# A change to a kernel

A Trainium2 kernel in raw Bass. Each change is traced through the code before it is run; then its result is given, and at the end why.

## The inputs

From the reference program:

~~~python
D_MODEL = 1024
BATCH = 1
SEQ = 256
DEPTH = 2
MIX_WIDTH = D_MODEL
ATT_WIDTH = MIX_WIDTH // 2
FOURIER_WIDTH = MIX_WIDTH - ATT_WIDTH
N_HEADS = 8
HEAD_DIM = ATT_WIDTH // (2 * N_HEADS)
V_HEAD_DIM = 2 * HEAD_DIM
N_FGROUPS = 4
FGROUP_DIM = FOURIER_WIDTH // N_FGROUPS
IN_COLS = 3 * ATT_WIDTH + FOURIER_WIDTH
D_FF = ((8 * D_MODEL + 3 * 256 - 1) // (3 * 256)) * 256
Q_BLOCK = 128
LN_EPS = 1e-5
SUBLN_EPS = 1e-5
ALPHA = (2.0 * DEPTH) ** 0.25
BETA = (8.0 * DEPTH) ** -0.25
LAMBDA_STD = 0.1
DEPTH_2 = 1
N_ATTN_HEADS = 8
HEAD_DIM_2 = 64
ATTN_WIDTH = N_ATTN_HEADS * HEAD_DIM_2
N_CONV_GROUPS = 8
CONV_GROUP_DIM = 64
CONV_WIDTH = N_CONV_GROUPS * CONV_GROUP_DIM
CONV_KSIZE = 3
D_FF_2 = 2816
N_SUBLAYERS = 3
N_MOD = 3
EPS = 1e-6
FFN_RES_WEIGHT = 0.5
MIX_IN_WIDTH = 3 * CONV_WIDTH + 3 * ATTN_WIDTH + 2 * D_MODEL
_drawn_inputs = setup_inputs
def setup_inputs(seed=0):
    out = dict(first_inputs(seed))
    for name, value in second_inputs(seed + 1).items():
        if name != "x":
            out[name + "_2"] = value
    return out
def setup_inputs(seed=0):
    import zlib
    import numpy as np
    out = dict(_drawn_inputs(seed))
    spreads = {}
    factors = {'ln_in_g': 4.515,
     'ln_in_b': 3.253,
     'lam_params': 4.548,
     'subln_g': 8.0,
     'b_f': 8.0,
     'ln1_g': 3.511,
     'ln1_b': 3.409,
     'ln2_g': 3.604,
     'ln2_b': 3.498,
     'norm1_g_2': 8.0,
     'norm2_g_2': 7.262,
     'b_merge_2': 8.0,
     'norm3_g_2': 64.0,
     'final_g_2': 7.961,
     'w_attn_out_2': 3.144}
    for name, (base, spread) in spreads.items():
        noise = np.random.default_rng([zlib.crc32(name.encode()), seed]).standard_normal(out[name].shape)
        drawn = base * np.exp(spread * noise) if base else spread * noise
        out[name] = __import__('jax').numpy.asarray(drawn.astype(out[name].dtype))
    for name, factor in factors.items():
        out[name] = (out[name] * factor).astype(out[name].dtype)
    return out
~~~

## The kernel

This version passes the check below. Parts that the changes do not touch are left out, as marked.

~~~python
import math
from contextlib import ExitStack
import numpy as np
import concourse.bass as bass
from concourse import mybir
F32 = mybir.dt.float32
F32R = mybir.dt.float32r
ALU = mybir.AluOpType
ACT = mybir.ActivationFunctionType
AX_X = mybir.AxisListType.X
P = 128
S = 256
D = 1024
KT = D // P
DEPTH = 2
# ... lines 16 to 18 left out
VD = 64
# ... lines 20 to 22 left out
SLOTS = 3
CH = 2048
LAYER_CHUNKS = 8 + 4 + 3 * FT
# ... lines 26 to 30 left out
MODS = 3 * KT
SHIFT_SCALE = 2 * KT
HALF = 512
# ... lines 34 to 37 left out
LN1_G, LN1_B, LN2_G, LN2_B, B_F, SUBLN, ONE_MINUS_LI, LAM_INIT, LAM_ROWS = 0, 8, 16, 24, 32, 36, 37, 38, 39
LAYER_COLS = LAM_ROWS + 4 * HD
LNI_G, LNI_B, C_COL, B_ADA, NORM_G, B_MERGE, CONV_W = 0, 8, 16, 24, 96, 120, 136
COMMON_COLS = CONV_W + 12
IDENT, TRI, ONES, MASK, DFT_S, DFT_C, DIST, Q_SCALE = 0, 128, 256, 384, 768, 1024, 1280, 1792
CONST_COLS = Q_SCALE + 4
LN_ROWS, GATE_ROWS, FINAL_ROW = 0, 10, 13
WORK = 10888
COS = S // 2 + 1
HUGE = 3.0e38
V0, V1, Q0, K0, Q1, K1, U0, U1, O0, G0 = 0, 1, 2, 3, 4, 5, 6, 7, 8, 12
def fused_blocks(nc, x, stream, ada, w_f, layer_params, common_params, rows, consts32, out):
    with ExitStack() as ctx:
        def sb(name, shape, dt=F32):
            return ctx.enter_context(nc.sbuf_tensor(name, shape, dt))
        def sem(name):
            return ctx.enter_context(nc.semaphore(name))
# ... lines 55 to 60 left out
        gate_rows = sb("gate_rows", [P, 3, D])
        x_full = sb("x_full", [P, 4, S])
        x_parts = sb("x_parts", [P, KT, 2, S], F32R)
        x_hi, x_lo = x_parts[:, :, 0, :], x_parts[:, :, 1, :]
# ... lines 65 to 71 left out
        lp = [sb(f"lp{l}", [P, LAYER_COLS]) for l in range(DEPTH)]
        cp = sb("cp", [P, COMMON_COLS])
        c_act = sb("c_act", [P, KT])
        mods = sb("mods", [P, 72])
        gains = sb("gains", [P, 3, KT])
# ... lines 77 to 83 left out
        def view(n, **dims):
            at = used[0]
# ... lines 86 to 106 left out
        gate_sums = work[:, used[0]:used[0] + D]
# ... lines 108 to 132 left out
        ident = c32[:, IDENT:IDENT + P]
# ... lines 134 to 154 left out
        banks = ctx.enter_context(nc.psum_tensor("bank", [P, 8, 512], F32))
        B = [banks[:, i, :] for i in range(8)]
        GATE, UP = banks[:, 0:2, :], banks[:, 2:4, :]
        RES = B[4:8]
        SCORES = B[4:8]
        XT = B[2:6]
        raw_landed = [sem(f"raw_landed{i}") for i in range(SLOTS)]
        hi_ready = sem("hi_ready")
        lo_ready = sem("lo_ready")
        chunk_done = sem("chunk_done")
        consts_landed = sem("consts_landed")
        ident_landed = sem("ident_landed")
        common_landed = sem("common_landed")
# ... lines 168 to 174 left out
        gate_rows_landed = sem("gate_rows_landed")
# ... lines 176 to 185 left out
        mods_step = sem("mods_step")
# ... lines 187 to 198 left out
        y_ready = sem("y_ready")
        z_ready = sem("z_ready")
# ... lines 201 to 206 stand in the diff
        h_ready = sem("h_ready")
        gate_rest_kept = sem("gate_rest_kept")
# ... lines 209 to 275 left out
        def back(n):
            return n if n < 2 * DEPTH else n - 1
# ... lines 278 to 282 left out
        CASTS = KT - 2
# ... lines 284 to 288 left out
        LT = LAYER_CHUNKS // SLOTS
# ... lines 290 to 316 left out
        def _(pool):
# ... lines 318 to 322 left out
            def load_gain_rows(n):
                for a in range(2):
                    pool.dma_start(gain_rows[:, a, :], rows[LN_ROWS + 2 * n + a:LN_ROWS + 2 * n + a + 1, :]
                                   .broadcast_to([P, D])).then_inc(gain_rows_landed, 16)
            def residual_stream(n, chunks):
                pool.wait_ge(gain_rows_landed, 32 * n + 32)
                pool.wait_ge(x_ready, 8 * n + 8)
                pool.wait_ge(lo_ready, chunks)
                pool.wait_ge(z_ready, Z_MADE[n + 1])
                pool.wait_ge(first_z_ready, 2 * n + 2)
                for b in range(4):
                    cols = slice(b % 2 * HALF, (b % 2 + 1) * HALF)
                    nc.gpsimd.tensor_tensor(h[:, b // 2, cols], z[:, b // 2, cols], gain_rows[:, 0, cols], ALU.mult)\
                        .then_inc(h_scaled, 1)
                for b in range(4):
                    cols = slice(b % 2 * HALF, (b % 2 + 1) * HALF)
                    pool.wait_ge(h_scaled, 4 * n + b + 1)
                    nc.gpsimd.tensor_tensor(h[:, b // 2, cols], h[:, b // 2, cols], gain_rows[:, 1, cols], ALU.add)\
                        .then_inc(h_ready, 1)
                pool.wait_ge(h_ready, 4 * n + 4)
# ... lines 343 to 353 left out
                        .then_inc(ada_landed, 16)
            nc.gpsimd.memset(neg_half, -0.5).then_inc(neg_half_ready, 1)
            nc.gpsimd.memset(ones_r[:, :].bitcast(F32), 1.0).then_inc(ones_ready, 1)
# ... lines 357 to 370 stand in the diff
                residual_stream(2 * l + 1, 3 * LT * l + G0 + 3)
                load_gain_rows(2 * l + 2)
                ada_tiles(l)
# ... lines 374 to 379 left out
            pool.dma_start(gain_rows[:, 0, :], rows[FINAL_ROW:FINAL_ROW + 1, :].broadcast_to([P, D]))\
# ... lines 381 to 385 left out
        def _(pe):
# ... lines 387 to 395 left out
            def projection(t, j, bank, xh, xl, ks=range(KT), order=tuple(range(KT)), natural=False, before=None):
                if ks[0] == 0:
                    pe.wait_ge(lo_ready, 3 * t + (j + 1))
                wh, wl = chunk(w_hi, j % SLOTS, KT), chunk(w_lo, j % SLOTS, KT)
                for i in ks:
# ... lines 401 to 408 left out
                        else:
                            last = passes(bank[:, n * S:(n + 1) * S], wh[:, k, cols], wl[:, k, cols], xh[:, k, :],
                                          xl[:, k, :], False, i == 0 and n == 0, i == KT - 1)
# ... lines 412 to 419 stand in the diff
                pe.wait_ge(x_ready, 8 * back(n) + k + 1)
            def split_projection(t, j, pair):
                pe.wait_ge(lo_ready, 3 * t + (j + 1))
                wh, wl = chunk(w_hi, j % SLOTS, KT), chunk(w_lo, j % SLOTS, KT)
                for k in range(KT):
                    for n in range(2):
                        cols = slice(n * P, (n + 1) * P)
                        nc.tensor.matmul(pair[:, n, :], wh[:, k, cols], x_parts[:, k, :, :].rearrange("p a n -> p (a n)"),
                                         start=k == 0, stop=False, skip_group_check=True)
                        last = nc.tensor.matmul(pair[:, n, 0:S], wl[:, k, cols], x_hi[:, k, :], start=False,
                                                stop=k == KT - 1, skip_group_check=True)
                last.then_inc(chunk_done, 1)
            def entry_projection(t, j, pair, n_in):
                pe.wait_ge(lo_ready, 3 * t + (j + 1))
                wh, wl = chunk(w_hi, j % SLOTS, KT), chunk(w_lo, j % SLOTS, KT)
                for k in range(KT):
                    high_row(n_in, k)
                    for part in (wh, wl):
                        for n in range(2):
                            nc.tensor.matmul(pair[:, n, 0:S], part[:, k, n * P:(n + 1) * P], x_hi[:, k, :],
                                             start=k == 0 and part is wh, stop=False, skip_group_check=True)
                    low_row(n_in, k)
                    for n in range(2):
                        last = nc.tensor.matmul(pair[:, n, S:2 * S], wh[:, k, n * P:(n + 1) * P], x_lo[:, k, :],
                                                start=False, stop=k == KT - 1, skip_group_check=True)
                last.then_inc(chunk_done, 1)
            def second_projection(t, j, pair):
# ... lines 447 to 454 left out
                for k in range(KT):
                    for n in range(2):
                        last = nc.tensor.matmul(pair[:, n, 0:S], wl[:, k, n * P:(n + 1) * P], x_hi[:, k, :],
                                                start=False, stop=k == KT - 1, skip_group_check=True)
                last.then_inc(chunk_done, 1)
            def token_projection(t, j, banks, c, n):
# ... lines 461 to 465 left out
                for i in range(4):
# ... lines 467 to 472 left out
                    for m in range(2):
                        nc.tensor.matmul(banks[m][:, :], x_hi[:, k, m * P:(m + 1) * P], wh[:, i, :], start=k == 0,
                                         stop=False, skip_group_check=True)
                    low_row(n, k)
                    for m in range(2):
                        nc.tensor.matmul(banks[m][:, :], x_lo[:, k, m * P:(m + 1) * P], wh[:, i, :], start=False,
# ... lines 479 to 483 left out
                for i in range(4):
# ... lines 485 to 487 left out
                    for m in range(2):
                        last = nc.tensor.matmul(banks[m][:, :], x_hi[:, k, m * P:(m + 1) * P], wl[:, i, :],
                                                start=False, stop=k == KT - 1, skip_group_check=True)
                last.then_inc(chunk_done, 1)
            def to_residual(t, j, source, first, before=lambda k: None, rows=range(2), banks=range(4), stop=False,
                            say=False):
                xh, xl, tiles = source
                pe.wait_ge(lo_ready, 3 * t + (j + 1))
                wh, wl = chunk(w_hi, j % SLOTS, 2), chunk(w_lo, j % SLOTS, 2)
                for i in rows:
# ... lines 498 to 504 left out
                if rows[-1] == 1 and banks[-1] == 3 or say:
# ... lines 506 to 513 left out
            def transposes(n):
                for b in range(4) if n in FIRST_Z else (0, 2, 1, 3):
# ... lines 516 to 522 left out
                    for k in range(4 * c, 4 * c + 4):
                        if m == 1 and k in (0, 2, 4):
                            pe.wait_ge(z_ready, made + k // 2 + 1)
                        last = nc.tensor.transpose(XT[k // 2][:, k % 2 * S + m * P:k % 2 * S + (m + 1) * P],
                                                   z[:, m, k * P:(k + 1) * P], ident)
                        if m == 1 and k % 2 == 1:
                            last.then_inc(transposed, 1)
            def ffn_down(t, j, step, first=False):
                pe.wait_ge(hid_ready, step + 1)
                to_residual(t, j, (hid_hi, hid_lo, (0, 1)), first)
            def last_downs(t, j, step):
                pe.wait_ge(hid_ready, step + 1)
                last_to_residual(t, j, ((hid_hi, hid_lo, (0, 1)), (hid_hi2, hid_lo2, (0, 1))),
                                 between=lambda: pe.wait_ge(hid_ready, step + 2))
            def ffn(t, j, f, n_in, with_ada):
# ... lines 538 to 542 left out
                entry_projection(t, j, GATE, n_in)
# ... lines 544 to 553 left out
            def sum_gates(f, pair, free=lambda c: None):
                for c in range(2):
                    free(c)
                    at = SHIFT_SCALE * P + c * HALF
                    nc.tensor.matmul(pair[c][:, :], ones, ada_acc[:, at:at + HALF], start=True, stop=True)\
# ... lines 559 to 573 left out
            for l in range(DEPTH):
                t = LT * l
# ... lines 576 to 596 left out
                def values(h):
                    pe.wait_ge(aT_ready, 8 * l + (h + 1))
                    bank = B[2 + h // 4]
                    for m in range(2):
                        at = m * S + h % 4 * VD
# ... lines 602 to 617 left out
                def fourier_features(f):
                    pe.wait_ge(folded_ready, 4 * l + 2 * f + 2)
                    for g in (2 * f, 2 * f + 1):
                        for c in range(2):
                            at = (2 * (g % 2) + c) * P
# ... lines 623 to 626 left out
                def fourier_tokens(f):
# ... lines 628 to 631 left out
                    for g in range(2):
                        for table, c, n in ((dft_cos, 0, COS), (dft_sin, 1, S - COS)):
                            at, of = g * S + c * COS, (2 * g + c) * P
# ... lines 635 to 649 left out
                def mixed_row(i, tile, banks=range(4)):
                    to_residual(t, O0 + i, (mix_hi, mix_lo, (tile - tile % 2, tile - tile % 2 + 1)), i == 0,
                                mixed_tile, rows=(tile % 2,), banks=banks)
# ... lines 653 to 775 left out
            for j in range(2, 20):
# ... lines 777 to 779 left out
                elif 6 <= j < 12:
                    pe.wait_ge(proj_evac, EV + j - 1)
                elif 12 <= j < 14:
                    pe.wait_ge(cx_evac, j - 11)
                elif j >= 14:
                    pe.wait_ge(proj_evac, EV + j - 3)
                if j < 6 or j >= 13:
                    projection(t, j, bank, x_hi, x_lo)
                    continue
                c = j - 6
                projection(t, j, bank, x_hi, x_lo, ks=range(0, 4))
# ... lines 791 to 796 left out
                projection(t, j, bank, x_hi, x_lo, ks=range(4, 8))
# ... lines 798 to 819 left out
            for i in range(2):
                to_residual(t, 24 + i, (x_hi, x_lo, (2 * i, 2 * i + 1)), i == 0, merged)
            last_to_residual(t, 26, ((x_hi, x_lo, (4, 5)), (x_hi, x_lo, (6, 7))), merged)
# ... lines 823 to 827 left out
        def _(act):
            def split(t, j, first=False):
                act.wait_ge(raw_landed[j % SLOTS], landed(t, j))
                if not first:
                    act.wait_ge(chunk_done, 3 * t + (j - 2))
                nc.scalar.activation(w_hi[j % SLOTS][:, :], raw[j % SLOTS][:, :], ACT.Copy).then_inc(hi_ready, 1)
# ... lines 834 to 845 stand in the diff
                    act.wait_ge(offset_ready, n + 1)
                else:
                    act.wait_ge(inv_root_ready, half_of(n, 0) + 1)
                for b in range(2):
                    cols = slice(b * HALF, (b + 1) * HALF)
                    if n < 4:
                        if n > 0:
                            act.wait_ge(summed, 4 * (n - 1) + b + 1)
                        nc.scalar.activation(z[:, 0, cols], h[:, 0, cols], ACT.Identity, bias=offset,
                                             scale=inv_root[:, 0:1]).then_inc(first_z_ready, 1)
                    else:
                        act.wait_ge(squares_done, b + 1)
                        nc.scalar.activation(z[:, 0, cols], h[:, 0, cols], ACT.Copy, scale=inv_root[:, 0:1])\
                            .then_inc(first_z_ready, 1)
            def sums_of_squares(n, banks=range(4)):
                for b in banks:
# ... lines 862 to 866 left out
                    nc.scalar.activation(z[:, b // 2, cols], h[:, b // 2, cols], ACT.Square, scale=D ** -0.5,
# ... lines 868 to 934 left out
            act.dma_start(cp[:, :], common_params).then_inc(common_landed, 16)
            act.wait_ge(common_landed, 16)
            nc.scalar.activation(c_act[:, :], cp[:, C_COL:C_COL + KT], ACT.Silu).then_inc(c_act_ready, 1)
# ... lines 938 to 940 left out
            for l in range(DEPTH):
# ... lines 942 to 951 left out
                def keep_query(j):
                    act.wait_ge(chunk_done, 3 * t + (j + 1))
                    for n in range(2):
                        k, bank = (n, B[2]) if j == Q0 else (n + 2, B[0])
                        last = nc.scalar.activation(qT[:, k, :], bank[:, n * S:(n + 1) * S], ACT.Copy,
                                                    scale=c32[:, Q_SCALE + k:Q_SCALE + k + 1])
# ... lines 958 to 999 left out
                def mix_attention(f):
                    act.wait_ge(onT_done, 2 * l + (f + 1))
                    nc.scalar.activation(mix_hi[:, 2 * f:2 * f + 2, :],
                                         B[2 + f][:, :].rearrange("p (e n) -> p e n", e=2), ACT.Copy,
                                         scale=subg).then_inc(mix_a_hi, 1)
# ... lines 1005 to 1088 left out
            act.wait_ge(mods_step, 1)
# ... lines 1090 to 1095 left out
            act.wait_ge(mods_step, 2)
# ... lines 1097 to 1099 left out
            for j in range(6):
# ... lines 1101 to 1108 left out
                if j % 2 == 0:
                    out, scale = qT[:, j - 2:j, :], VD ** -0.5
                else:
                    out, scale = kT[:, j - 3:j - 1, :], 1.0
                nc.scalar.activation(out, bank, ACT.Copy, scale=scale).then_inc(proj_evac, 1)
                split(t, j + 3)
            def log1p_exp(h):
# ... lines 1116 to 1121 left out
                nc.scalar.activation(buf, buf, ACT.Exp, scale=-1.0).then_inc(soft_step, 1)
                act.wait_ge(soft_step, 3 * h + 2)
                nc.scalar.activation(buf, buf, ACT.Ln, bias=1.0).then_inc(soft_step, 1)
# ... lines 1125 to 1161 left out
            for j in range(12, 20):
                act.wait_ge(chunk_done, 3 * t + j + 1)
                for n in range(2):
                    tile = 2 * (j % 4) + n
                    which = (j - 12) // 4
                    last = nc.scalar.activation((sig_a, sig_b)[which][:, tile, :], B[j % 2][:, n * S:(n + 1) * S],
                                                ACT.Sigmoid,
                                                bias=cp[:, B_MERGE + 8 * which + tile:B_MERGE + 8 * which + tile + 1])
# ... lines 1170 to 1189 left out
            act.wait_ge(mods_step, 3)
# ... lines 1191 to 1195 left out
        def _(dve):
            def split(t, j):
                dve.wait_ge(hi_ready, 3 * t + (j + 1))
                nc.vector.tensor_tensor(w_lo[j % SLOTS][:, :], raw[j % SLOTS][:, :],
                                        w_hi[j % SLOTS][:, :].bitcast(F32), ALU.subtract).then_inc(lo_ready, 1)
# ... lines 1201 to 1216 left out
            def layer_stats(n, b):
                m = b // 2
                nc.vector.bn_stats(bn[:, b, :], tile_of(h, b)).then_inc(bn_done, 1)
                if b % 2 == 1:
# ... lines 1221 to 1224 left out
                    nc.vector.tensor_scalar(spread[:, m:m + 1], moments[:, m, 1:2], LN_EPS, None, ALU.add)\
                        .then_inc(spread_ready, 1)
            def layer_residual(n, chunks, banks=range(4)):
                dve.wait_ge(h_ready, 4 * n)
                for b in banks:
                    bank_summed(n, b, chunks)
                    nc.vector.scalar_tensor_tensor(tile_of(h, b), tile_of(h, b), ALPHA, RES[b][:, :], ALU.mult,
                                                   ALU.add).then_inc(summed, 1)
# ... lines 1233 to 1236 left out
            def first_offset(n):
                dve.wait_ge(inv_root_ready, 2 * n + 1)
                nc.vector.scalar_tensor_tensor(offset, moments[:, 0, 0:1], -1.0, inv_root[:, 0:1], ALU.mult, ALU.mult)\
                    .then_inc(offset_ready, 1)
            def layer_scaled(n):
                dve.wait_ge(inv_root_ready, 2 * n + 2)
                for b, start, stop in LAST_Z:
                    nc.vector.tensor_scalar(piece_of(z, b, start, stop), piece_of(h, b, start, stop), moments[:, 1, 0:1],
                                            inv_root[:, 1:2], ALU.subtract, ALU.mult).then_inc(z_ready, 1)
            def gated_residual(n, chunks):
                i = n - 6
                for b in range(4):
                    bank_summed(n, b, chunks)
                    nc.vector.scalar_tensor_tensor(tile_of(z, b), RES[b][:, :], 1.0 if i == 1 else 0.5,
                                                   gate_rows[:, i, b % 2 * HALF:(b % 2 + 1) * HALF], ALU.mult,
                                                   ALU.mult).then_inc(gated, 1)
                    dve.wait_ge(gated, 4 * i + b + 1)
                    nc.vector.tensor_tensor(tile_of(h, b), tile_of(h, b), tile_of(z, b), ALU.add).then_inc(summed, 1)
                    if b == 2:
                        sum_of_squares(n, 0)
            def sum_of_squares(n, m):
                dve.wait_ge(squares_done, 4 * (n - 5) + 2 * m + 2)
                nc.vector.tensor_scalar(spread[:, m:m + 1], squares[:, 2 * m:2 * m + 1], squares[:, 2 * m + 1:2 * m + 2],
                                        RMS_EPS, ALU.add, ALU.add).then_inc(spread_ready, 1)
            def rms_scaled(n, m):
                dve.wait_ge(inv_root_ready, half_of(n, m) + 1)
                for b, start, stop in LAST_Z if m == 1 else ((0, 0, HALF), (1, 0, HALF)):
                    nc.vector.tensor_scalar(piece_of(z, b, start, stop), piece_of(h, b, start, stop),
                                            inv_root[:, m:m + 1], None, ALU.mult).then_inc(z_ready, 1)
            def rms_norm(n, t, j):
# ... lines 1267 to 1269 left out
                    rms_scaled(n, 0)
                sum_of_squares(n, 1)
# ... lines 1272 to 1288 stand in the diff
                                        cp[:, B_ADA + MODS * f:B_ADA + MODS * f + SHIFT_SCALE], ALU.add)\
                    .then_inc(ada_kept, 1)
                dve.wait_ge(ada_kept, f + 1)
                nc.vector.scalar_tensor_tensor(gains[:, f, :], mods[:, MODS * f + KT:MODS * f + 2 * KT], 1.0,
                                               cp[:, NORM_G + KT * f:NORM_G + KT * f + KT], ALU.add, ALU.mult)\
                    .then_inc(mods_step, 1)
            def keep_gates(f):
                dve.wait_ge(gate_rows_landed, 48)
                for c in range(2):
                    dve.wait_ge(gate_sums_kept, 2 * f + c + 1)
                    row = gate_rows[:, f, c * HALF:(c + 1) * HALF]
                    nc.vector.tensor_tensor(row, gate_sums[:, c * HALF:(c + 1) * HALF], row, ALU.add)\
                        .then_inc(gates_kept, 1)
            def ffn(t, j, f, with_ada, final=False):
                def gate_summed(n):
                    dve.wait_ge(gate_rest_kept, n + 1)
                    rest = gate_rest.rearrange("p (a n) -> p a n", a=2)
                    nc.vector.tensor_tensor(rest, GATE[:, :, 0:S], rest, ALU.add).then_inc(gate_ready, 1)
                def after_up(n, first=False):
                    dve.wait_ge(up_rest_kept, n + 1)
                    rest = up_sum.rearrange("p (a n) -> p a n", a=2)
                    nc.vector.tensor_tensor(rest, UP[:, :, 0:S], rest, ALU.add).then_inc(up_ready, 1)
# ... lines 1311 to 1314 left out
                    nc.vector.tensor_tensor(hidden, gate_act, up_sum, ALU.mult).then_inc(hidden_ready, 1)
                def hidden_lo(n, hi=hid_hi, lo=hid_lo):
                    dve.wait_ge(hidden_ready, n + 1)
                    dve.wait_ge(hid_hi_ready, n + 1)
                    nc.vector.tensor_tensor(lo[:, :, :].rearrange("p k n -> p (k n)"), hidden,
                                            hi[:, :, :].rearrange("p k n -> p (k n)").bitcast(F32), ALU.subtract)\
                        .then_inc(hid_ready, 1)
                def ada_tile(i):
# ... lines 1323 to 1325 left out
                    nc.vector.tensor_scalar(acc, ada_raw[:, 0, :], c_act[:, 0:1], None, ALU.mult).then_inc(ada_step, 1)
                    for k in range(1, KT):
                        dve.wait_ge(ada_step, KT * a + k)
                        nc.vector.scalar_tensor_tensor(acc, ada_raw[:, k, :], c_act[:, k:k + 1], acc, ALU.mult,
                                                       ALU.add).then_inc(ada_step, 1)
# ... lines 1331 to 1368 left out
                if b == 2:
                    first_offset(0)
            for l in range(DEPTH):
# ... lines 1372 to 1378 stand in the diff
                    dve.wait_ge(hi_ready, 1)
                    nc.vector.tensor_tensor(w_lo[0][:, CH // 2:], raw[0][:, CH // 2:],
                                            w_hi[0][:, CH // 2:].bitcast(F32), ALU.subtract).then_inc(lo_ready, 1)
                    input_split(0, range(KT // 2, KT))
# ... lines 1383 to 1389 stand in the diff
                split(t, 3)
                dve.wait_ge(common_landed, 16)
                dve.wait_ge(c_act_ready, 1)
                dve.wait_ge(params_landed, 16 * DEPTH)
                lam_rows = lp[l][:, LAM_ROWS:LAM_ROWS + 4 * HD]
                nc.vector.tensor_tensor(lam_prod, lam_rows[:, 0:2 * HD], lam_rows[:, 2 * HD:4 * HD], ALU.mult)\
# ... lines 1396 to 1399 left out
                nc.vector.tensor_scalar(subg, lp[l][:, SUBLN:SUBLN + 1], lp[l][:, ONE_MINUS_LI:ONE_MINUS_LI + 1],
                                        math.sqrt(VD), ALU.mult, ALU.mult)
                def add_bias(h):
                    for c in range(2):
# ... lines 1404 to 1407 left out
                        for m in range(2):
                            last = nc.vector.tensor_tensor_reduce(
                                out=probs[:, h % 3, c, m, :], in0=SCORES[u][:, m * S:(m + 1) * S], in1=dist[:, m, :],
                                scale=2.0 ** -(h + 1), scalar=HUGE, op0=ALU.add, op1=ALU.min,
                                accum_out=neg_max[:, h % 3, c, m:m + 1])
                        last.then_inc(biased, 1)
                def combine(h):
# ... lines 1415 to 1417 left out
                    nc.vector.scalar_tensor_tensor(ratios, sums[:, h, 0, :], neg_lam, inv_sums, ALU.mult, ALU.mult)\
                        .then_inc(ratios_ready, 1)
                    dve.wait_ge(ratios_ready, 8 * l + h + 1)
                    for m in range(2):
                        nc.vector.scalar_tensor_tensor(probs[:, h % 3, 0, m, :], probs[:, h % 3, 1, m, :],
                                                       ratios[:, m:m + 1], probs[:, h % 3, 0, m, :], ALU.mult,
                                                       ALU.add).then_inc(a_ready, 1)
                def fold(f):
# ... lines 1426 to 1428 left out
                    for c, op in ((0, ALU.add), (1, ALU.subtract)):
                        nc.vector.tensor_tensor(folded[:, c, g, :], u_s[:, g, 1:P + 1], u_s[:, g, S - 1:P - 1:-1], op)\
                            .then_inc(folded_ready, 1)
                def bias_columns():
                    dve.wait_ge(first_done, l + 1)
                    nc.vector.scalar_tensor_tensor(y_bias, B[2][:, 0:GROUPS], S ** -0.5, lp[l][:, B_F:B_F + GROUPS],
                                                   ALU.mult, ALU.add).then_inc(y_bias_ready, 1)
                def unfold(g):
                    bank, at = B[2] if g < 2 else B[0], g % 2 * S
                    y, bias = y_full[:, g % 2, :], y_bias[:, g:g + 1]
# ... lines 1439 to 1442 left out
                    nc.vector.tensor_scalar(y[:, 0:COS:P], cosines[:, g, 0:COS:P], bias, None, ALU.add)
# ... lines 1444 to 1449 left out
                def mix_fourier(g):
                    dve.wait_ge(mix_f_hi, 4 * l + (g + 1))
                    nc.vector.tensor_tensor(mix_lo[:, 4 + g, :], y_full[:, g % 2, :], mix_hi[:, 4 + g, :].bitcast(F32),
                                            ALU.subtract).then_inc(mix_f_ready, 1)
                def head_variance(f):
                    at = 4 * l + 2 * f
# ... lines 1456 to 1462 left out
                    dve.wait_ge(head_step, at + 2)
                    nc.vector.tensor_tensor(head_var[:, f, :], head_ms[:, f, :], head_eps[:, f, :], ALU.add)\
                        .then_inc(head_var_ready, 1)
                def head_scaled(f):
                    dve.wait_ge(head_rstd_ready, 2 * l + f + 1)
                    nc.vector.tensor_tensor(on_s[:, f, :, :].rearrange("p m (h n) -> p (m h) n", n=VD),
                                            B[2 + f][:, :].rearrange("p (a n) -> p a n", n=VD),
                                            head_rstd[:, f, :].unsqueeze(2).broadcast_to([P, 8, VD]), ALU.mult)\
                        .then_inc(on_ready, 1)
                def mix_attention(f):
                    dve.wait_ge(mix_a_hi, 2 * l + (f + 1))
                    nc.vector.scalar_tensor_tensor(mix_lo[:, 2 * f:2 * f + 2, :],
                                                   B[2 + f][:, :].rearrange("p (e n) -> p e n", e=2), subg,
                                                   mix_hi[:, 2 * f:2 * f + 2, :].bitcast(F32), ALU.mult,
                                                   ALU.subtract).then_inc(mix_a_ready, 1)
                dve.wait_ge(lam_exp_ready, l + 1)
                nc.vector.tensor_scalar(neg_lam, lam_exp[:, 1:2], lam_exp[:, 0:1], lp[l][:, LAM_INIT:LAM_INIT + 1],
                                        ALU.subtract, ALU.subtract).then_inc(neg_lam_ready, 1)
# ... lines 1481 to 1520 left out
                mix_fourier(2)
                mix_fourier(3)
# ... lines 1523 to 1529 stand in the diff
                if l + 1 < DEPTH:
                    layer_residual(2 * l + 2, LAYER_CHUNKS * (l + 1))
            def last_rows(m):
                for b in (2 * m, 2 * m + 1):
                    nc.vector.scalar_tensor_tensor(tile_of(z, b), tile_of(h, b), moments[:, m, 0:1],
                                                   gain_rows[:, 0, b % 2 * HALF:(b % 2 + 1) * HALF], ALU.subtract,
                                                   ALU.mult).then_inc(y_ready, 1)
                dve.wait_ge(inv_root_ready, half_of(4, m) + 1)
                for b in (2 * m, 2 * m + 1):
                    dve.wait_ge(y_ready, b + 1)
                    nc.vector.scalar_tensor_tensor(tile_of(h, b), tile_of(z, b), inv_root[:, m:m + 1],
                                                   gain_rows[:, 1, b % 2 * HALF:(b % 2 + 1) * HALF], ALU.mult,
                                                   ALU.add).then_inc(h_ready, 1)
# ... lines 1543 to 1545 left out
            last_rows(0)
            layer_residual(4, LAYER_CHUNKS * DEPTH, (2,))
            sum_of_squares(5, 0)
# ... lines 1549 to 1561 stand in the diff
            split(t, 2)
            split(t, 3)
            dve.wait_ge(consts_landed, 16)
# ... lines 1565 to 1573 left out
            def softplus(h):
# ... lines 1575 to 1577 left out
                nc.vector.scalar_tensor_tensor(soft[h % 3], log_a[:, h % 4, :], 0.0, remain[:, h % 2, :], ALU.max,
                                               ALU.add).then_inc(soft_raw, 1)
            def log_sigmoid(h):
                nc.vector.scalar_tensor_tensor(log_a[:, h % 4, :], log_a[:, h % 4, :], 0.0, remain[:, h % 2, :],
                                               ALU.min, ALU.subtract).then_inc(log_sig_ready, 1)
            def soft_low(h):
                dve.wait_ge(soft_hi_ready, h + 1)
                nc.vector.tensor_tensor(soft_lo[h % 2], soft[h % 3], soft_hi[h % 2].bitcast(F32), ALU.subtract)\
                    .then_inc(soft_ready, 1)
            def subtract_remainder(h):
                dve.wait_ge(rem_done, h + 1)
                dve.wait_ge(log_sig_ready, h + 1)
                nc.vector.tensor_tensor(log_a[:, h % 4, :], log_a[:, h % 4, :], B[4 + h % 2][:, 0:384],
                                        ALU.subtract).then_inc(log_a_ready, 1)
            def heads_lo(p):
                dve.wait_ge(o2_hi, p + 1)
                nc.vector.tensor_tensor(mix_lo[:, p, :], B[6 + p % 2][:, 0:S], mix_hi[:, p, :].bitcast(F32),
                                        ALU.subtract).then_inc(o2_ready, 1)
            def conv(i):
                dve.wait_ge(chunk_done, 3 * t + 11 + i)
                dve.wait_ge(proj_evac, 8 * DEPTH + 10)
                nc.vector.tensor_tensor(vpad[:, 2 * i:2 * i + 2, 2:S + 2],
                                        B[i][:, :].rearrange("p (m n) -> p m n", m=2), gate_c[:, 2 * i:2 * i + 2, :],
                                        ALU.mult).then_inc(cx_evac, 1)
                dve.wait_ge(cx_evac, i + 1)
                dve.wait_ge(pads_ready, 1)
                for n in (2 * i, 2 * i + 1):
                    y = conv_y[:, n, :]
                    tap = [cp[:, CONV_W + 4 * w + n:CONV_W + 4 * w + n + 1] for w in range(3)]
                    nc.vector.tensor_scalar(y, vpad[:, n, 0:S], tap[0], None, ALU.mult).then_inc(conv_step, 1)
                    for w in (1, 2):
                        dve.wait_ge(conv_step, 4 * n + w)
                        nc.vector.scalar_tensor_tensor(y, vpad[:, n, w:w + S], tap[w], y, ALU.mult, ALU.add)\
                            .then_inc(conv_step, 1)
                    dve.wait_ge(conv_step, 4 * n + 3)
                    nc.vector.tensor_tensor(y, y, gate_b[:, n, :], ALU.mult).then_inc(conv_step, 1)
# ... lines 1614 to 1633 left out
            for n in range(4):
                dve.wait_ge(conv_hi, n + 1)
                nc.vector.tensor_tensor(mix_lo[:, 4 + n, :], conv_y[:, n, :], mix_hi[:, 4 + n, :].bitcast(F32),
                                        ALU.subtract).then_inc(conv_ready, 1)
            for j in range(12, 20):
                split(t, j + 3)
            for j, banks in ((20, B[2:4]), (21, B[4:6])):
                dve.wait_ge(chunk_done, 3 * t + j + 1)
                dve.wait_ge(proj_evac, 8 * DEPTH + 18)
                for q in range(2):
                    p = 2 * (j - 20) + q
                    nc.vector.tensor_tensor(branch[:, 2 * p:2 * p + 2, :],
                                            banks[q][:, :].rearrange("p (m n) -> p m n", m=2),
                                            sig_a[:, 2 * p:2 * p + 2, :], ALU.mult).then_inc(branch_a, 1)
                split(t, j + 3)
            for j, banks in ((22, B[6:8]), (23, B[0:2])):
                dve.wait_ge(chunk_done, 3 * t + j + 1)
                for q in range(2):
                    p = 2 * (j - 22) + q
                    nc.vector.tensor_tensor(sig_b[:, 2 * p:2 * p + 2, :],
                                            banks[q][:, :].rearrange("p (m n) -> p m n", m=2),
                                            sig_b[:, 2 * p:2 * p + 2, :], ALU.mult).then_inc(branch_b, 1)
                for q in range(2):
# ... lines 1657 to 1659 left out
                    nc.vector.tensor_tensor(branch[:, 2 * p:2 * p + 2, :], branch[:, 2 * p:2 * p + 2, :],
                                            sig_b[:, 2 * p:2 * p + 2, :], ALU.add).then_inc(merged_done, 1)
                for q in range(2):
# ... lines 1663 to 1665 left out
                    nc.vector.tensor_tensor(x_lo[:, 2 * p:2 * p + 2, :], branch[:, 2 * p:2 * p + 2, :],
                                            x_hi[:, 2 * p:2 * p + 2, :].bitcast(F32), ALU.subtract)\
                        .then_inc(merged_ready, 1)
                split(t, j + 3)
            split(t, 27)
# ... lines 1671 to 1677 stand in the diff
            gated_residual(8, N_CHUNKS)
            dve.wait_ge(final_row_landed, 16)
            def out_tile(b):
                m = b // 2
                dve.wait_ge(inv_root_ready, 2 * 8 + m + 1)
                nc.vector.scalar_tensor_tensor(tile_of(z, b), tile_of(h, b), inv_root[:, m:m + 1],
                                               gain_rows[:, 0, b % 2 * HALF:(b % 2 + 1) * HALF], ALU.mult,
                                               ALU.mult).then_inc(out_ready, 1)
# ... lines 1686 to 1693 left out
def _ffn_chunks(w_gu, w_down):
    gate, up, down = _tiles(w_gu[:, :FF], KT, 256), _tiles(w_gu[:, FF:], KT, 256), _tiles(w_down, 2, D)
# ... lines 1696 to 1725 left out
def kernel(**inputs):
# ... lines 1727 to 1748 left out
    for l in range(DEPTH):
        lam_init = 0.8 - 0.6 * math.exp(-0.3 * l)
        rows = a["lam_params"][l]
        for at, v in ((LN1_G, a["ln1_g"][l]), (LN1_B, a["ln1_b"][l]), (LN2_G, a["ln2_g"][l]),
                      (LN2_B, a["ln2_b"][l]), (B_F, a["b_f"][l])):
# ... lines 1754 to 1761 left out
    rows = [a["ln_in_g"], a["ln_in_b"]]
# ... lines 1763 to 1782 left out
~~~

## The check

Each version is built for the chip and then run in the instruction-level simulator with its race detector on. The run must end, and the outputs must be finite and agree with the reference within bounds. A version can fail by a data race, a semaphore race, a deadlock, NaN or inf, wrong values, a read of memory that it has not written, or a refusal by the build. The simulator fills memory that was never written with NaN and refuses most reads of bytes that still belong to an earlier tile.

## Change 1, to the kernel above

~~~diff
--- before.py
+++ after.py
@@ -201,6 +201,8 @@
         transposed = sem("transposed")
         x_full_ready = sem("x_full_ready")
         x_hi_ready = sem("x_hi_ready")
+        first_hi_ready = sem("first_hi_ready")
+        first_full_ready = sem("first_full_ready")
         last_hi_ready = sem("last_hi_ready")
         x_ready = sem("x_ready")
         h_scaled = sem("h_scaled")
@@ -357,14 +359,15 @@
             pool.wait_ge(neg_half_ready, 1)
             inverse_root(0)
             pool.wait_ge(raw_landed[1], 16)
+            load_gain_rows(0)
             for l in range(DEPTH):
                 pool.dma_start(lp[l][:, :], layer_params[l]).then_inc(params_landed, 16)
-            load_gain_rows(0)
-            for i in range(3):
-                pool.dma_start(gate_rows[:, i, :], rows[GATE_ROWS + i:GATE_ROWS + i + 1, :].broadcast_to([P, D]))\
-                    .then_inc(gate_rows_landed, 16)
             for l in range(DEPTH):
-                residual_stream(2 * l, 3 * LT * l + 4)
+                residual_stream(2 * l, 3 * LT * l + (4 if l > 0 else 3))
+                if l == 0:
+                    for i in range(3):
+                        pool.dma_start(gate_rows[:, i, :], rows[GATE_ROWS + i:GATE_ROWS + i + 1, :]
+                                       .broadcast_to([P, D])).then_inc(gate_rows_landed, 16)
                 load_gain_rows(2 * l + 1)
                 head_roots(l)
                 inverse_root(2 * l + 1)
@@ -412,8 +415,10 @@
                 if ks[-1] == KT - 1:
                     last.then_inc(chunk_done, 1)
             def high_row(n, k):
-                if k < CASTS:
-                    pe.wait_ge(x_hi_ready, CASTS * back(n) + k + 1)
+                if k == 0:
+                    pe.wait_ge(first_hi_ready, back(n) + 1)
+                elif k < CASTS:
+                    pe.wait_ge(x_hi_ready, (CASTS - 1) * back(n) + k)
                 else:
                     pe.wait_ge(last_hi_ready, (KT - CASTS) * back(n) + k - CASTS + 1)
             def low_row(n, k):
@@ -834,12 +839,17 @@
             def input_full(n, gain, shift, ks=range(KT)):
                 for k in ks:
                     act.wait_ge(transposed, 4 * back(n) + k // 2 + 1)
+                    source = XT[k // 2][:, k % 2 * S:(k % 2 + 1) * S]
+                    if k == 0:
+                        nc.scalar.activation(x_hi[:, 0, :], source, ACT.Identity, bias=shift(0), scale=gain(0))\
+                            .then_inc(first_hi_ready, 1)
+                        continue
                     if k >= 4:
                         act.wait_ge(x_ready, 8 * back(n) + k - 3)
-                    nc.scalar.activation(x_full[:, k % 4, :], XT[k // 2][:, k % 2 * S:(k % 2 + 1) * S], ACT.Identity,
-                                         bias=shift(k), scale=gain(k)).then_inc(x_full_ready, 1)
+                    nc.scalar.activation(x_full[:, k % 4, :], source, ACT.Identity, bias=shift(k), scale=gain(k))\
+                        .then_inc(x_full_ready, 1)
                     if k >= CASTS:
-                        act.wait_ge(x_full_ready, 8 * back(n) + k + 1)
+                        act.wait_ge(x_full_ready, 7 * back(n) + k)
                         nc.scalar.activation(x_hi[:, k, :], x_full[:, k % 4, :], ACT.Copy).then_inc(last_hi_ready, 1)
             def first_scaled(n):
                 if n < 4:
@@ -1272,17 +1282,29 @@
                 rms_scaled(n, 1)
                 if n < 7:
                     keep_shifts(n - 4)
-            def input_split(n, ks=range(KT)):
+            def first_row(n, gain, shift):
+                dve.wait_ge(transposed, 4 * back(n) + 1)
+                if n > 0:
+                    dve.wait_ge(x_ready, 8 * back(n))
+                nc.vector.tensor_scalar(x_full[:, 0, :], XT[0][:, 0:S], gain, shift, ALU.mult, ALU.add)\
+                    .then_inc(first_full_ready, 1)
+                dve.wait_ge(first_full_ready, back(n) + 1)
+                dve.wait_ge(first_hi_ready, back(n) + 1)
+                nc.vector.tensor_tensor(x_lo[:, 0, :], x_full[:, 0, :], x_hi[:, 0, :].bitcast(F32), ALU.subtract)\
+                    .then_inc(x_ready, 1)
+            def input_split(n, ks):
                 for k in ks:
-                    at = 8 * back(n) + k + 1
-                    dve.wait_ge(x_full_ready, at)
+                    dve.wait_ge(x_full_ready, 7 * back(n) + k)
                     if k < CASTS:
                         nc.vector.tensor_copy(x_hi[:, k, :], x_full[:, k % 4, :]).then_inc(x_hi_ready, 1)
-                        dve.wait_ge(x_hi_ready, CASTS * back(n) + k + 1)
+                        dve.wait_ge(x_hi_ready, (CASTS - 1) * back(n) + k)
                     else:
                         dve.wait_ge(last_hi_ready, (KT - CASTS) * back(n) + k - CASTS + 1)
                     nc.vector.tensor_tensor(x_lo[:, k, :], x_full[:, k % 4, :], x_hi[:, k, :].bitcast(F32),
                                             ALU.subtract).then_inc(x_ready, 1)
+            def modulation_column(i):
+                dve.wait_ge(mods_step, i + 1)
+                return gains[:, i, 0:1], mods[:, MODS * i:MODS * i + 1]
             def keep_shifts(f):
                 dve.wait_ge(shifts_reduced, f + 1)
                 nc.vector.tensor_tensor(mods[:, MODS * f:MODS * f + SHIFT_SCALE], B[1][:, 0:SHIFT_SCALE],
@@ -1372,7 +1394,9 @@
                 t = LT * l
                 layer_scaled(2 * l)
                 if l == 0:
-                    input_split(0, range(0, KT // 2))
+                    dve.wait_ge(common_landed, 16)
+                    first_row(0, cp[:, LNI_G:LNI_G + 1], cp[:, LNI_B:LNI_B + 1])
+                    input_split(0, range(1, KT // 2))
                     dve.wait_ge(first_half_hi, 2)
                     nc.vector.tensor_tensor(w_lo[0][:, 0:CH // 2], raw[0][:, 0:CH // 2],
                                             w_hi[0][:, 0:CH // 2].bitcast(F32), ALU.subtract).then_inc(first_half_lo, 1)
@@ -1383,7 +1407,8 @@
                     split(t, 1)
                 else:
                     keep_shifts(l - 1)
-                    input_split(2 * l, range(0, KT // 2))
+                    first_row(2 * l, lp[l - 1][:, LN2_G:LN2_G + 1], lp[l - 1][:, LN2_B:LN2_B + 1])
+                    input_split(2 * l, range(1, KT // 2))
                     split(t, 1)
                     input_split(2 * l, range(KT // 2, KT))
                 split(t, 2)
@@ -1523,7 +1548,8 @@
                 split(t, 12)
                 layer_residual(2 * l + 1, LAYER_CHUNKS * l + O0 + 4)
                 layer_scaled(2 * l + 1)
-                input_split(2 * l + 1)
+                first_row(2 * l + 1, lp[l][:, LN1_G:LN1_G + 1], lp[l][:, LN1_B:LN1_B + 1])
+                input_split(2 * l + 1, range(1, KT))
                 split(t, 13)
                 split(t, 14)
                 ffn(t, G0, l, True)
@@ -1549,13 +1575,15 @@
             layer_residual(4, LAYER_CHUNKS * DEPTH, (3,))
             last_rows(1)
             rms_norm(5, FFN1_T, 1)
-            input_split(5)
+            first_row(5, *modulation_column(0))
+            input_split(5, range(1, KT))
             split_part(FFN1_T, 1, 1, 4)
             split(FFN1_T, 2)
             ffn(FFN1_T, 0, 2, True)
             gated_residual(6, 3 * MIX_T)
             rms_norm(6, MIX_T, 1)
-            input_split(6, range(0, KT // 2))
+            first_row(6, *modulation_column(1))
+            input_split(6, range(1, KT // 2))
             split(MIX_T, 1)
             input_split(6, range(KT // 2, KT))
             t = MIX_T
@@ -1671,7 +1699,8 @@
             split(t, 28)
             gated_residual(7, 3 * MIX_T + MIX_CHUNKS)
             rms_norm(7, t, 29)
-            input_split(7)
+            first_row(7, *modulation_column(2))
+            input_split(7, range(1, KT))
             split(t, 29)
             split(t, 30)
             ffn(MIX_T, MIX_CHUNKS, 3, False, final=True)
~~~

### Trace

1. The diff, hunk by hunk.
 - New semaphores `first_hi_ready` and `first_full_ready`.
 - Pool: `load_gain_rows(0)` goes ahead of the `lp` DMAs, the `gate_rows` DMAs go behind `residual_stream(0, ...)`, and that stream waits for `lo_ready` 3 instead of 4.
 - PE `high_row`: row 0 waits on `first_hi_ready`, and `x_hi_ready` counts 5 per input.
 - ACT `input_full`: row 0 goes straight from `XT[0]` to `x_hi[:, 0, :]`, and `x_full_ready` counts 7 per input.
 - DVE: new `first_row` and `modulation_column`; `input_split` starts at row 1.
 - Callers for n = 0, 1, 2, 3, 5, 6, 7 use `first_row` with columns of `cp`, `lp`, or `gains`/`mods`.

2. Do the pool moves break a load? `residual_stream(0)` waits `gain_rows_landed` 32, and the two DMAs of `load_gain_rows(0)` give 32. The DVE waits `params_landed` at `16 * DEPTH` = 32 before later use of `lp`, and that is its full count. `keep_gates` still has `dve.wait_ge(gate_rows_landed, 48)`, fed by three DMAs of 16. They now issue after the pool's wait `h_ready` 4, which needs `x_ready` 8, `z_ready` and `first_z_ready`. None of these needs the gate rows. The next gain rows still issue after `h_ready` 4, so the old rows are fully read.

3. Does `lo_ready` 3 instead of 4 drop a needed order? The stream reads `z` and `gain_rows` and writes `h`. The last readers of the old `h` are the DVE's `layer_scaled(0)`, signalled by `z_ready`, and ACT's `first_scaled(0)`, signalled by `first_z_ready`; both waits stay. The fourth weight split touches only `raw`, `w_hi` and `w_lo`. The count 3 is reached by splits 0, 1 and 2, which precede `split(t, 3)` on the DVE. This closes.

4. Counts. `CASTS` = 6. Rows 1 to 5 give five `x_hi_ready` per input; for back(n) = 0, row 1 waits 1 and row 5 waits 5; for back = 1, row 1 waits 6. `x_full_ready` gets rows 1 to 7, seven each: n = 0 row 7 waits 7, n = 2 row 1 waits 15, and n = 7 (back 6) row 7 waits 49, the total of seven inputs. `last_hi_ready` remains two per input. `x_ready` is one from `first_row` plus seven, so 8 per input, and the thresholds at `low_row` and the pool are unchanged. `first_hi_ready` and `first_full_ready` reach back(n)+1, so n = 5 waits 5 after inputs 0, 1, 2, 3.

5. Slot 0 of `x_full`. Rows 0 and 4 share it. Row 0 is now written by the DVE and row 4 by ACT. For n = 2, the DVE waits `x_ready` 16 before its write, so its own read of row 4 of n = 1 has completed; that read had waited for ACT's write through `x_full_ready`. ACT at k = 4 waits `8 * back(n) + k - 3`, i.e. 17, which is `first_row`'s last increment, so both reads and the DVE write are behind it. ACT's copy of rows 6 and 7 uses slots 2 and 3. At n = 0 no earlier write exists. The slot is closed by these two waits.

6. Who may still be reading `x_hi[:, 0, :]` when ACT writes it? PE matmuls of the previous input precede the transposes that raise `transposed`, and the Trainium skill "TensorE: Matmul & The Clock Gate" states that matmuls complete in program order. The previous DVE subtraction raised `x_ready`, which PE awaited in `low_row` before those transposes. At n = 7 the previous contents are the merged tiles; the projection under `merged` consumed them before `transposes(7)`. The new `x_lo` row 0 has the same chain. No open writer is found.

7. Are the two halves of row 0 consistent? ACT rounds `scale * in + bias` into F32R; the DVE computes multiply then add in fp32 and subtracts the rounded high part. Their sum is the DVE value, whatever last-bit difference exists between the engines. The subtraction waits on both `first_full_ready` and `first_hi_ready`, so the same-engine read after write has its semaphore.

8. Columns. n = 0 reads `cp` LNI after the new `common_landed` 16 wait; ACT had already issued that DMA for its own gain. n = 1 and 3 take `lp[l]` LN1, n = 2 takes `lp[0]` LN2. For n = 5, `modulation_column(0)` waits `mods_step` 1, raised by `keep_shifts(0)` in layer 1. `rms_norm(5)` runs `keep_shifts(1)` for n = 6, and `rms_norm(6)` runs `keep_shifts(2)` for n = 7. Shift is column `24 * i` and gain is `gains[:, i, 0:1]`, matching `keep_shifts`; its increment follows the `ada_kept` wait, so `mods` is covered too. All are [128, 1] fp32 pointer scalars, with one tensor input from PSUM: legal.

9. Can a cycle form? `first_row` waits on `transposed` and on ACT's row 0, which waits only on `transposed`. ACT's k = 4 waits for the DVE's row 0, which the DVE issues before `input_split`. No wait points back.

10. Bank 2. Could PE overwrite `XT[0]` under the DVE's new read? The following projection waits in `low_row(n, 0)` on `x_ready` 8·back+1, raised after that read, before the UP phase can use bank 2. Could a transpose still be writing it? `transposed` comes after both column tiles and both m of the bank, so no.

11. ACT and the DVE now both read bank 2 after the same `transposed` value, with nothing between them; ACT's k = 1 reads its other half too. The Trainium skill "PSUM — Partial Sum Buffer" says that on silicon two readers on one bank and quadrant also collide. Elsewhere the printed code, such as `mix_attention` and `gate_summed`, orders the two engines. Neither access writes, so as a memory race between bytes there is none; whether the simulator's detector counts two reads as a bank conflict is not settled by any printed line.

12. Left-out lines may hold other waits on the rescaled semaphores; nothing printed shows one. Counts, slot reuse, columns and the cycle test all close. The riskiest new access is the DVE read of `XT[0]`: its data is closed by the `transposed` wait and its later overwrite by `low_row`, with the unordered pair of reads as the remaining doubt. The forecast is a pass, with a bank conflict as the main alternative.

Verdict before the run: it passes the check (chance of passing: 66 in 100).

### Result

The version failed with a data race.

~~~text
PsumBankConflict: PSUM bank conflict (core 0): Activation READ(bank) and the earlier DVE READ(bank) both use PSUM bank 2, partitions 0-31, and nothing orders them: the earlier instruction is DVE instruction #13 and engine Activation is only synchronized with DVE instructions through #10.
Prior Instruction I-6228 : DVE TensorScalarPtr wait:S[transposed]>=1 out=[dt.float32@x_full_set:[[1024, 128], [1, 256]]] in=[dt.float32@bank_set+1024:[[4096, 128], [1, 256]], dt.float32@cp_set:[[148, 128], [1, 1]], dt.float32@cp_set+8:[[148, 128], [1, 1]]] op0=AluOpType.mult reverse0=False op1=AluOpType.add reverse1=False apply_transpose=False is_tensor_scalar_addr=False is_scalar_tensor_tensor=False is_tensor_tensor_scan=False negate_second_output=False  update:S[first_full_ready]++1
Current Instruction I-4999 : ACT Activation wait:S[transposed]>=1 out=[dt.float32r@x_parts_set:[[4096, 128], [1, 256]]] in=[dt.float32@bank_set+1024:[[4096, 128], [1, 256]], dt.float32@cp_set+8:[[148, 128], [1, 1]], dt.float32@cp_set:[[148, 128], [1, 1]], 0] func=ActivationFunctionType.Identity  update:S[first_hi_ready]++1
~~~

## Trying a fix

Step 11 found this fault. The prior DVE `TensorScalarPtr` and the current ACT `Activation` both read PSUM bank 2 after `transposed` 1, and nothing orders #13, as ACT is synchronized only through #10. Row 0 needs a handover both ways, since ACT's row 1 reads that bank too.

~~~diff
--- before.py
+++ after.py
@@ -845,4 +845,6 @@
                             .then_inc(first_hi_ready, 1)
                         continue
+                    if k == 1:
+                        act.wait_ge(first_full_ready, back(n) + 1)
                     if k >= 4:
                         act.wait_ge(x_ready, 8 * back(n) + k - 3)
@@ -1285,4 +1287,5 @@
             def first_row(n, gain, shift):
                 dve.wait_ge(transposed, 4 * back(n) + 1)
+                dve.wait_ge(first_hi_ready, back(n) + 1)
                 if n > 0:
                     dve.wait_ge(x_ready, 8 * back(n))
@@ -1290,5 +1293,4 @@
                     .then_inc(first_full_ready, 1)
                 dve.wait_ge(first_full_ready, back(n) + 1)
-                dve.wait_ge(first_hi_ready, back(n) + 1)
                 nc.vector.tensor_tensor(x_lo[:, 0, :], x_full[:, 0, :], x_hi[:, 0, :].bitcast(F32), ALU.subtract)\
                     .then_inc(x_ready, 1)
~~~

Bank 2 is now read by ACT for row 0, by the DVE after `first_hi_ready`, and by ACT for row 1 after `first_full_ready`, for every input. No count changes. The new ACT wait needs only `first_row`, which needs ACT's row 0 and work that row 4 already awaited, so a cycle is unlikely. The remaining risk is a later fault that the first stop hid, perhaps in left-out lines. Chance of passing: 85 in 100.

The patched version passed the check.

The run confirms that the order ACT row 0, DVE read, ACT row 1 on bank 2 passes the check; the patched version was not run on a chip. The patch cures the fault. It gives up the overlap of the DVE's read with ACT's reads of rows 0 and 1, but keeps row 0's direct path into `x_hi`. The moved wait and the added wait were not tested separately. The `transposed` wait kept in `first_row` is now redundant.

## Why change 1 failed

The deciding rule is in the Trainium skill "PSUM — Partial Sum Buffer": two engines may not use one bank and partition quadrant at once, even when both only read. Before the change, in the printed row path, ACT alone read `XT` and the DVE took `x_full` from SBUF behind `x_full_ready`. On a chip, overlapping reads raise `PSUM_COLLISION`, and colliding readers mostly get wrong data.

The trace in hindsight. Step 11 found the exact pair, and row 1 as well, but turned away from it: "Neither access writes, so as a memory race between bytes there is none". The page it cited counts reads against reads, and that should have decided the verdict. Step 12 left it as "the remaining doubt" and forecast a pass.

The printed code showed the missing order. In the failing version the DVE awaits `first_hi_ready` only after it has issued its read, and ACT awaits `first_full_ready` nowhere in the printed lines.

Step 5's `x_ready` wait and step 10's `low_row` wait hold, but they protect slot 0 of `x_full` and the later overwrite of the bank; they do not separate these reads. The patched version moves the `first_hi_ready` wait ahead of the DVE's read and adds the `first_full_ready` wait before ACT's row 1.

To carry over. When a change gives a second engine an access to a PSUM bank, check that the two engines' accesses to one bank and quadrant are ordered with each other, since a shared wait on the producer's semaphore does not order them and read against read already collides.
